# Modulated-norm trunk with convolution branch, sigmoid attention branch and gated output

A Trainium2 kernel in Tile, and a series of changes to it. Each change is traced through the code, then its result is given.

The kernel normalises and modulates the input in four 512-column chunks, held in SBUF as high and low parts `hT(g)`, so that each product with them is three TensorE matmuls (as in `mm3`). It then forms query, key and value groups, the gated convolution and the gate blocks, and parks the results in DRAM tiles such as `qst_d`, `ga_d` and `cv_d`. Attention runs over 80 units (head, `rc`, `g`) in steps of four; each step interleaves scores, transposes, value matmuls, the remaining dense blocks from `filler()` and, near the end, the output phase `y_tiles`. Pools give each tag a fixed number of slots, and Tile derives the waits that the data needs from the accesses in trace order. From `pin[0] = True` to `pin[0] = False`, the TensorE instructions also keep their program order.

## The inputs

The reference program's inputs, by name, type and shape:

~~~text
x: float32 [1, 2048, 1024]
c: float32 [1, 1024]
w_ada: float32 [1, 1024, 3072]
b_ada: float32 [1, 3072]
norm_g: float32 [1, 1024]
w_in: float32 [1, 1024, 5632]
q_gain: float32 [1, 64]
k_gain: float32 [1, 64]
w_dw: float32 [1, 31, 512]
b_dw: float32 [1, 512]
ln_g: float32 [1, 512]
ln_b: float32 [1, 512]
w_conv_out: float32 [1, 512, 1024]
w_sb_out: float32 [1, 512, 1024]
w_out: float32 [1, 1024, 1024]
~~~

## The kernel

This version passes the check below. Parts that the changes do not touch are left out, as marked.

~~~python
from contextlib import ExitStack
import concourse.bass as bass
import concourse.tile as tile
from concourse import mybir
from concourse.masks import make_identity
from concourse._compat import with_exitstack
F32 = mybir.dt.float32
F32R = mybir.dt.float32r
BF16 = mybir.dt.bfloat16
I32 = mybir.dt.int32
AF = mybir.ActivationFunctionType
ALU = mybir.AluOpType
AX = mybir.AxisListType
PSUM = bass.MemoryType.PSUM
DRAM = bass.MemoryType.DRAM
P = 128
SEQ = 2048
D = 1024
KC = D // P
CH = 512
NCH = SEQ // CH
NTB = SEQ // P
DC = 512
JC = DC // P
CW = 31
NH = 8
HD = 64
EPS = 1e-6
MAGIC = 0x5F3759DF
NXT = 8
NWA = 3
RATE = 4
NP = 3
LATE = 600
B_GLU_A, B_GLU_B, B_GA = 0, 4, 8
B_GB, B_MA, B_MB = 24, 28, 36
def f(ap):
    return ap.bitcast(F32)
@with_exitstack
def trunk_kernel(
    ctx: ExitStack,
    tc: tile.TileContext,
    x_n: bass.AP,
# ... lines 44 to 48 left out
    w_in: bass.AP,
    w_qkv: bass.AP,
    q_gain: bass.AP,
    k_gain: bass.AP,
# ... lines 53 to 55 left out
    ln_b: bass.AP,
    w_cs: bass.AP,
    w_out: bass.AP,
    out_t: bass.AP,
):
    nc = tc.nc
    cp = ctx.enter_context(tc.tile_pool(name="cp", bufs=1))
    dp = ctx.enter_context(tc.tile_pool(name="dp", bufs=1, space=DRAM))
    def dram(name, shape, dt):
        return dp.tile(shape, dt, name=name, tag=name)
    def rsqrt(pool, v, n, tag, pool_eng=False):
        y = pool.tile([P, n], F32, tag=tag + "y", name=tag + "y")
        t = pool.tile([P, n], F32, tag=tag + "t", name=tag + "t")
# ... lines 69 to 85 left out
    def split_into(src, hi, lo, lo_eng=None):
        for o in range(0, 1024, CH):
            s = slice(o, o + CH)
            wl = wpa.tile([P, CH], F32, tag="wl", name="wl", bufs=2)
            nc.sync.dma_start(wl, src[:, s])
            nc.scalar.copy(out=hi[:, s], in_=wl)
            (lo_eng or nc.gpsimd).tensor_tensor(out=lo[:, s], in0=wl, in1=f(hi[:, s]),
                                                op=ALU.subtract)
    def load_piece(pool, src):
        hi = pool.tile([P, 1024], F32R, tag="whi", name="whi")
        lo = pool.tile([P, 1024], F32R, tag="wlo", name="wlo")
        split_into(src, hi, lo)
        return hi, lo
    pin = [False]
    def mm(*a, **k):
        i = nc.tensor.matmul(*a, **k)
        if pin[0]:
            tc.keep_in_program_order(i)
    def tr(*a):
        i = nc.tensor.transpose(*a)
        if pin[0]:
            tc.keep_in_program_order(i)
    def mm3(ps, whi, wlo, rhi, rlo, start, stop):
        mm(ps, whi, rhi, start=start, stop=False)
        mm(ps, whi, rlo, start=False, stop=False)
        mm(ps, wlo, rhi, start=False, stop=stop)
    def dense(ps, w, rhs, nk, k0=0):
        whi, wlo = w
        rhi, rlo = rhs
        for kc in range(nk):
            s = slice((k0 + kc) * P, (k0 + kc + 1) * P)
            mm3(ps, whi[:, s], wlo[:, s], rhi[kc], rlo[kc], kc == 0, kc == nk - 1)
    ident = cp.tile([P, P], F32, name="ident")
    make_identity(nc, ident)
    invc = cp.tile([P, 1], F32, name="invc")
# ... lines 121 to 131 left out
    wpa = ctx.enter_context(tc.tile_pool(name="wpa", bufs=2))
    hst = ExitStack()
    hp = hst.enter_context(tc.tile_pool(name="hp", bufs=1))
    hT_ = {}
    def h_tiles(pool, g):
        hT_[g] = tuple([pool.tile([P, CH], F32R, name=f"h{p}{kc}_{g}") for kc in range(KC)]
                       for p in ("hi", "lo"))
    def hT(g):
        return hT_[g]
    ORDER = list(reversed(range(NCH)))
    for g in ORDER[:3]:
        h_tiles(hp, g)
    with ExitStack() as s1:
        sm = s1.enter_context(tc.tile_pool(name="sm1", reuse_waits="tile", bufs=2,
                                           side="right"))
        def load_const(ap, n, name):
            t = sm.tile([P, n], F32, name=name, bufs=1)
            nc.sync.dma_start(t, ap)
            return t
        npiece = [0]
        def piece(src):
            npiece[0] += 1
            return load_piece(wpb if npiece[0] % 3 == 0 else wpa, src)
        def nat_mm(ps, w2, b, half, i, kc, start, stop):
            rh, rl = hT(b)
            t = slice((2 * half + i) * P, (2 * half + i + 1) * P)
            w = slice((kc % 4) * 256, (kc % 4 + 1) * 256)
            wh, wl = w2[kc // 4][0][:, w], w2[kc // 4][1][:, w]
            mm(ps[:, i, :], rh[kc][:, t], wh, start=start, stop=False)
            mm(ps[:, i, :], rh[kc][:, t], wl, start=False, stop=False)
            mm(ps[:, i, :], rl[kc][:, t], wh, start=False, stop=stop)
        def nat_tile(pd, w2, b, half):
            ps = pd.tile([P, 2, 256], F32, tag="pd", name="pd")
            for i in range(2):
                for kc in range(KC):
                    nat_mm(ps, w2, b, half, i, kc, kc == 0, kc == KC - 1)
            return ps
        sq_ = ExitStack()
        qp = sq_.enter_context(tc.tile_pool(name="qp", reuse_waits="tile", bufs=1, side="right"))
        pd = sq_.enter_context(tc.tile_pool(name="pd1", reuse_waits="tile", bufs=5, space=PSUM))
        pt = sq_.enter_context(tc.tile_pool(name="pt1", reuse_waits="tile", bufs=3, space=PSUM))
        mod = sm.tile([P, 24], F32, name="mod", bufs=1)
        gate = cp.tile([P, KC], F32, name="gate")
        def mod_col(j, ca, wa):
            nc.sync.dma_start(wa, w_ada[j])
            nc.vector.scalar_tensor_tensor(out=wa, in0=wa, scalar=1.0, in1=ca,
                                           op0=ALU.mult, op1=ALU.mult,
                                           accum_out=mod[:, j:j + 1])
        todo = []
        deferred = []
        def tick():
            for d in deferred:
                d[0] -= 1
            while deferred and deferred[0][0] <= 0:
                deferred.pop(0)[1]()
            pump(RATE)
        def pump(n):
            with tc.high_priority(offset=-LATE):
                for _ in range(min(n, len(todo))):
                    todo.pop(0)()
        def qk_group(grp, isk, chunks=ORDER, w2=None, ps0=None, eng=nc.gpsimd, tmp=None):
            w2 = w2 or ps0 or [piece(w_qkv[grp, i]) for i in range(2)]
            h4 = (grp % 2) * 4
            dst = kst_d if isk else qst_d
            for b in chunks:
                ssq = sm.tile([P, 4, 4], F32, tag="ssq", name="ssq")
                qn = qp.tile([P, 4, 4, HD], F32, tag="qn", name="qn", bufs=2)
                for half in range(2):
                    tb = slice(2 * half, 2 * half + 2)
                    ps = ps0[half] if ps0 else nat_tile(pd, w2, b, half)
                    nc.scalar.copy(out=qn[:, tb].rearrange("p t h d -> p t (h d)"), in_=ps)
                    if tmp is not None:
                        sq = tmp.tile([P, 8, HD], F32, tag="sqv", name="sqv", bufs=1)
                        qh = qn[:, tb].rearrange("p t h d -> p (t h) d")
                        nc.vector.tensor_tensor(out=sq, in0=qh, in1=qh, op=ALU.mult)
                        nc.vector.tensor_reduce(
                            out=ssq[:, tb].rearrange("p t h -> p (t h)"), in_=sq, axis=AX.X,
                            op=ALU.add)
                    else:
                        sq = qp.tile([P, HD], F32, tag="sqq", name="sqq", bufs=2)
                        for i in range(2):
                            for h in range(4):
                                nc.scalar.activation(
                                    out=sq, in_=qn[:, 2 * half + i, h, :], func=AF.Square,
                                    accum_out=ssq[:, 2 * half + i, h:h + 1])
                    tick()
                v = sm.tile([P, 16], F32, tag="qv", name="qv")
                eng.tensor_scalar(out=v, in0=ssq.rearrange("p t h -> p (t h)"),
                                        scalar1=1.0 / HD, scalar2=EPS,
                                        op0=ALU.mult, op1=ALU.add)
                r = rsqrt(sm, v, 16, "qr", eng is nc.gpsimd)
                q3 = qn.rearrange("p t h d -> p (t h) d")
                eng.tensor_tensor(out=q3, in0=q3,
                                        in1=r.unsqueeze(2).to_broadcast([P, 16, HD]),
                                        op=ALU.mult)
                for pr in range(2):
                    deferred.append([3 + pr, lambda qn=qn, b=b, pr=pr:
                                     transposed(qn, pr, dst, h4, b, isk)])
        def transposed(qn, pr, dst, h4, b, isk):
            if True:
                ps = pt.tile([P, CH], F32, tag="pt", name="pt")
                for t in range(4):
                    tr(
                        ps[:, t * P:(t + 1) * P],
                        qn[:, t, 2 * pr:2 * pr + 2, :].rearrange("p h d -> p (h d)"), ident)
                hi = cvp.tile([P, CH], F32R, tag="qhi", name="qhi", bufs=1)
                lo = cvp.tile([P, CH], F32R, tag="qlo", name="qlo", bufs=1)
                if isk:
                    nc.scalar.mul(hi, ps, gain)
                    nc.vector.scalar_tensor_tensor(out=lo, in0=ps, scalar=gain, in1=f(hi),
                                                   op0=ALU.mult, op1=ALU.subtract)
                else:
                    nc.scalar.copy(out=hi, in_=ps)
                    nc.vector.tensor_tensor(out=lo, in0=ps, in1=f(hi), op=ALU.subtract)
                for i in range(2):
                    hd = slice(i * HD, (i + 1) * HD)
                    dd = dst[h4 + 2 * pr + i][b]
                    nc.sync.dma_start(dd[0:HD], f(hi[hd]))
                    nc.sync.dma_start(dd[HD:P], f(lo[hd]))
        a_s = sm.tile([P, KC], F32, name="a_s", bufs=1)
        b_s = sm.tile([P, KC], F32, name="b_s", bufs=1)
        def xn_pair(tb0, pool, bufs, pool_eng=False):
            ss = sm.tile([P, 2], F32, tag="ss", name="ss")
            xs = []
            for i in range(2):
                xt = pool.tile([P, D], F32, tag="xt", name="xt", bufs=bufs)
                nc.sync.dma_start(xt, x_n[(tb0 + i) * P:(tb0 + i + 1) * P, :])
                sq = pool.tile([P, D], BF16, tag="sq", name="sq", bufs=1)
                nc.scalar.activation(out=sq, in_=xt, func=AF.Square, accum_out=ss[:, i:i + 1])
                xs.append(xt)
            nc.vector.tensor_scalar(out=ss, in0=ss, scalar1=1.0 / D, scalar2=EPS,
                                    op0=ALU.mult, op1=ALU.add)
            r = rsqrt(sm, ss, 2, "nx", pool_eng)
            for i in range(2):
                nc.vector.tensor_scalar(out=xs[i], in0=xs[i], scalar1=r[:, i:i + 1],
                                        scalar2=None, op0=ALU.mult)
            return xs
        def x_block(xs, kc):
            n = len(xs) * P
            ps = pt.tile([P, CH], F32, tag="pt", name="pt")
            for i, xt in enumerate(xs):
                tr(ps[:, i * P:(i + 1) * P], xt[:, kc * P:(kc + 1) * P], ident)
            return ps[:, :n]
        def modulate(src, hf, g, o, kc, act, lo_eng):
            t = slice(o, o + src.shape[1])
            hi, lo = (h[kc][:, t] for h in hT(g))
            a_, b_ = a_s[:, kc:kc + 1], b_s[:, kc:kc + 1]
            if act[0]:
                nc.scalar.activation(out=hf, in_=src, func=AF.Identity, scale=a_, bias=b_)
            else:
                nc.vector.tensor_scalar(out=hf, in0=src, scalar1=a_, scalar2=b_,
                                        op0=ALU.mult, op1=ALU.add)
            if act[1]:
                nc.scalar.copy(out=hi, in_=hf)
            else:
                nc.vector.tensor_copy(hi, hf)
            lo_eng.tensor_tensor(out=lo, in0=hf, in1=f(hi), op=ALU.subtract)
        def h_half(g, o, pool, bufs):
            xs = xn_pair(4 * g + o, pool, bufs)
            for kc in range(KC):
                hf = pool.tile([P, CH], F32, tag="hf", name="hf", bufs=4)[:, :2 * P]
                modulate(x_block(xs, kc), hf, g, o * P, kc, (1, 0),
                         nc.vector if kc % 4 == 0 else nc.gpsimd)
        with tc.tile_pool(name="hx", reuse_waits="tile", bufs=1) as hx:
            g0 = ORDER[0]
            w2_q1 = [(hx.tile([P, D], F32R, name=f"w1h{i}"), hx.tile([P, D], F32R, name=f"w1l{i}"))
                     for i in range(2)]
            crow = hx.tile([P, D], F32, tag="wa", name="crow", bufs=NWA)[0:1]
            nc.sync.dma_start(crow, c)
            one = sm.tile([1, 1], F32, name="one", bufs=1)
            nc.gpsimd.memset(one, 1.0)
            ca = hx.tile([P, D], F32, name="ca", bufs=1)
            xs = xn_pair(4 * g0, hx, NXT)
            for o in range(0, D, CH):
                s = slice(o, o + CH)
                ps = pt.tile([P, CH], F32, tag="pt", name="pc")
                mm(ps, one.to_broadcast([1, P]), crow[:, s], start=True, stop=True)
                nc.scalar.activation(out=ca[:, s], in_=ps, func=AF.Sigmoid)
                nc.vector.tensor_tensor(out=ca[:, s], in0=ps, in1=ca[:, s], op=ALU.mult)
            xs += xn_pair(4 * g0 + 2, hx, NXT, True)
            ba = load_const(b_ada, 24, "ba")
            ng = load_const(norm_g, KC, "ng")
            ba1 = sm.tile([P, KC], F32, name="ba1", bufs=1)
            nc.vector.tensor_scalar(out=ba1, in0=ba[:, KC:2 * KC], scalar1=1.0, scalar2=None,
                                    op0=ALU.add)
            w2_q0 = []
            qk_ps = [[pd.tile([P, 2, 256], F32, tag="pd", name="pd") for _ in range(2)]
                     for _ in range(2)]
            for kc in range(KC):
                for j in (8 + kc, kc):
                    mod_col(j, ca, hx.tile([P, D], F32, tag="wa", name="wa", bufs=NWA))
                if kc < 2:
                    w2_q0.append(load_piece(wpa, w_qkv[0, kc]))
                elif kc < 4:
                    split_into(w_qkv[1, kc - 2], *w2_q1[kc - 2])
                nc.vector.tensor_tensor(out=b_s[:, kc:kc + 1], in0=mod[:, kc:kc + 1],
                                        in1=ba[:, kc:kc + 1], op=ALU.add)
                nc.vector.scalar_tensor_tensor(out=a_s[:, kc:kc + 1], in0=mod[:, 8 + kc:9 + kc],
                                               scalar=ba1[:, kc:kc + 1], in1=ng[:, kc:kc + 1],
                                               op0=ALU.add, op1=ALU.mult)
                modulate(x_block(xs, kc), hx.tile([P, CH], F32, tag="hf", name="hf", bufs=4),
                         g0, 0, kc, (1, 1),
                         nc.gpsimd if kc < KC - 1 else nc.vector)
                for half in range(2):
                    for i in range(2):
                        nat_mm(qk_ps[0][half], w2_q0, g0, half, i, kc,
                               kc == 0 and i == 0, kc == KC - 1 and i == 1)
            for kc in range(KC):
                for half in range(2):
                    for i in range(2):
                        nat_mm(qk_ps[1][half], w2_q1, g0, half, i, kc,
                               kc == 0 and i == 0, kc == KC - 1 and i == 1)
            for o in (0, 2):
                h_half(ORDER[1], o, hx, NXT)
            qk_group(0, False, ORDER[:1], ps0=qk_ps[0], eng=nc.vector, tmp=hx)
            qk_group(1, False, ORDER[:1], ps0=qk_ps[1], eng=nc.vector, tmp=hx)
            for o in (0, 2):
                h_half(ORDER[2], o, hx, NXT)
        h0 = hst.enter_context(tc.tile_pool(name="h0", reuse_waits="tile", bufs=1))
        h_tiles(h0, ORDER[3])
        wpb = s1.enter_context(tc.tile_pool(name="wpb", reuse_waits="tile", bufs=1))
        with tc.tile_pool(name="hz", reuse_waits="tile", bufs=1) as hz:
            for o in (0, 2):
                h_half(ORDER[3], o, hz, 4)
            wdw = load_const(w_dw, JC * CW, "wdw")
            bdw = load_const(b_dw, JC, "bdw")
            lng = load_const(ln_g, JC, "lng")
# ... lines 359 to 362 left out
        with tc.tile_pool(name="cvp", reuse_waits="tile", bufs=2, side="right") as cvp:
            HALF = SEQ // 2
            ca = cvp.tile([P, D], F32, name="ca", bufs=1)
            nc.sync.dma_start(ca, c.to_broadcast([P, D]))
            sg = cvp.tile([P, D], F32, tag="accp", name="cs", bufs=1)
            nc.scalar.activation(out=sg, in_=ca, func=AF.Sigmoid)
            nc.vector.tensor_tensor(out=ca, in0=ca, in1=sg, op=ALU.mult)
            def conv_half(j, g, u):
                acc = {}
                w0 = j * CW
                def tap(k):
                    s = CW - 1 - k
                    wk = wdw[:, w0 + k:w0 + k + 1]
                    if k < NP:
                        if k == 0:
                            acc["p"] = cvp.tile([P, HALF], F32, tag="accp", name="accp", bufs=1)
# ... lines 379 to 382 left out
                        for o in range(0, HALF, CH):
                            t = cvp.tile([P, CH], F32, tag="tmp", name="tmp", bufs=1)
                            nc.scalar.mul(t, u[:, s + o:s + o + CH], wk)
                            nc.gpsimd.tensor_tensor(out=acc["p"][:, o:o + CH], in0=t,
                                                    in1=acc["p"][:, o:o + CH], op=ALU.add)
                        return
                    us = u[:, s:s + HALF]
                    if k == NP:
                        acc["v"] = cvp.tile([P, HALF], F32, tag="acc", name="acc")
# ... lines 392 to 397 left out
                def last():
                    if NP:
                        nc.vector.tensor_tensor(out=acc["v"], in0=acc["v"], in1=acc["p"],
                                                op=ALU.add)
                    nc.sync.dma_start(cv_d[j][g], acc["v"])
# ... lines 403 to 412 left out
            def glu(j):
                us = {}
                w = piece(w_in[B_GLU_B + j])
                for g in ORDER:
                    hf_, o = g // 2, (g % 2) * CH
                    if hf_ not in us:
                        us[hf_] = cvp.tile([P, HALF + CW - 1], F32, tag="u", name="u", bufs=4)
                    ps = pd.tile([P, CH], F32, tag="pd", name="pd")
                    dense(ps, w, hT(g), KC)
                    nc.scalar.activation(out=us[hf_][:, o:o + CH], in_=ps, func=AF.Sigmoid)
                    tick()
                w = piece(w_in[B_GLU_A + j])
                nc.gpsimd.memset(us[1][:, HALF:], 0.0)
                for g in ORDER:
                    hf_, o = g // 2, (g % 2) * CH
                    u = us[hf_][:, o:o + CH]
                    ps = pd.tile([P, CH], F32, tag="pd", name="pd")
                    dense(ps, w, hT(g), KC)
                    nc.vector.tensor_tensor(out=u, in0=ps, in1=u, op=ALU.mult)
                    if g % 2 == 0:
                        if hf_ == 0:
                            nc.scalar.copy(out=us[0][:, HALF:], in_=us[1][:, :CW - 1])
                        conv_half(j, hf_, us[hf_])
                    tick()
            def silu_block(blk, dst, after=None):
                w = piece(w_in[blk])
                for g in range(NCH):
                    ps = pd.tile([P, CH], F32, tag="pd", name="pd")
                    dense(ps, w, hT(g), KC)
                    sg = cvp.tile([P, CH], F32, tag="sg", name="sg", bufs=1)
                    nc.scalar.activation(out=sg, in_=ps, func=AF.Sigmoid)
                    nc.vector.tensor_tensor(out=sg, in0=ps, in1=sg, op=ALU.mult)
                    nc.sync.dma_start(dst[g], sg)
                    tick()
            qk_group(0, False, ORDER[1:], w2_q0, eng=nc.vector)
            pin[0] = True
            glu(0)
            for kc in range(KC):
                todo.insert(2 * kc, lambda kc=kc: mod_col(
                    16 + kc, ca, qp.tile([P, D], F32, tag="qn", name="wa", bufs=2)))
            todo.insert(2 * KC, lambda: nc.vector.tensor_tensor(
                out=gate, in0=mod[:, 16:24], in1=ba[:, 16:24], op=ALU.add))
            silu_block(B_GA, ga_d[0])
            glu(1)
            silu_block(B_GA + 1, ga_d[1])
            qk_group(1, False, ORDER[1:])
            glu(2)
            qk_group(2, True)
            glu(3)
            silu_block(B_GA + 2, ga_d[2])
            qk_group(3, True)
            silu_block(B_GA + 3, ga_d[3])
            silu_block(B_GB, gb_d[0])
            while deferred:
                deferred.pop(0)[1]()
            pump(len(todo))
        sq_.close()
        with ExitStack() as sl:
            vp = sl.enter_context(tc.tile_pool(name="vp", reuse_waits="tile", bufs=1,
                                               side="right"))
            lp = sl.enter_context(tc.tile_pool(name="lnp", reuse_waits="tile", bufs=1,
                                               side="right"))
            pd = sl.enter_context(tc.tile_pool(name="pd1b", reuse_waits="tile", bufs=5,
                                               space=PSUM))
            pm = sl.enter_context(tc.tile_pool(name="pm1", reuse_waits="tile", bufs=1,
                                               space=PSUM))
            ones = lp.tile([P, P], F32, name="ones")
            nc.gpsimd.memset(ones, 1.0)
            onesr = lp.tile([P, P], F32R, name="onesr")
            nc.vector.tensor_scalar(out=onesr, in0=ones, scalar1=1.0 / DC, scalar2=None,
                                    op0=ALU.mult)
            def ln_load(g):
                cs = slice((g % 2) * CH, (g % 2 + 1) * CH)
                cv = []
                for j in range(JC):
                    t = lp.tile([P, CH], F32, tag=f"cv{j}", name=f"cv{j}", bufs=2)
                    nc.sync.dma_start(t, cv_d[j][g // 2][:, cs])
                    cv.append(t)
                return cv
            def presum(tiles):
                t1 = lp.tile([P, CH], F32, tag="t1", name="t1")
                t2 = lp.tile([P, CH], F32, tag="t2", name="t2")
                nc.gpsimd.tensor_tensor(out=t1, in0=tiles[0], in1=tiles[1], op=ALU.add)
                nc.vector.tensor_tensor(out=t2, in0=tiles[2], in1=tiles[3], op=ALU.add)
                nc.vector.tensor_tensor(out=t1, in0=t1, in1=t2, op=ALU.add)
                return t1
            def diag(cols):
                dg = lp.tile([P, 4, P], F32, tag="dg", name="dg", bufs=1)
                for i in range(4):
                    nc.vector.tensor_scalar(out=dg[:, i, :], in0=ident, scalar1=cols[:, i:i + 1],
                                            scalar2=None, op0=ALU.mult)
                return dg
            def spread(dg):
                pb_ = pm.tile([P, CH], F32, tag="psb", name="psb")
                for i in range(4):
                    mm(pb_[:, i * P:(i + 1) * P], ones, dg[:, i, :],
                                     start=True, stop=True)
                return pb_
            def mean_in(cv):
                t1 = presum(cv)
                hl = lp.tile([P, 2, CH], F32R, tag="hl", name="hl")
                nc.scalar.copy(out=hl[:, 0, :], in_=t1)
                nc.vector.tensor_tensor(out=hl[:, 1, :], in0=t1, in1=f(hl[:, 0, :]),
                                        op=ALU.subtract)
                return hl
            def ln_all():
# ... lines 519 to 522 left out
                for n_, g in enumerate(ORDER):
                    mub = pm.tile([P, CH], F32, tag="psb", name="mub")
# ... lines 525 to 529 left out
                    for j in range(JC):
                        nc.vector.tensor_tensor(out=cv[j], in0=cv[j], in1=mub, op=ALU.subtract)
                        sq = lp.tile([P, CH], F32, tag=f"sq{j}", name=f"sq{j}")
# ... lines 533 to 538 left out
                    vs = pm.tile([P, 4], F32, tag="pst", name="pst")
                    for i in range(4):
                        mm(vs[:, i:i + 1], t1[:, i * P:(i + 1) * P], invc, start=True, stop=True)
                    va = sm.tile([P, 4], F32, tag="va", name="va")
# ... lines 543 to 549 left out
                    for j in range(JC):
# ... lines 551 to 555 left out
                        gt = lp.tile([P, CH], F32, tag="gt", name="gt")
                        nc.sync.dma_start(gt, ga_d[j][g])
                        sg = lp.tile([P, CH], F32, tag=f"sq{j}", name="lsg")
# ... lines 559 to 567 left out
            def v_group(grp):
                w2 = [piece(w_qkv[grp, i]) for i in range(2)]
                h4 = (grp % 2) * 4
                for b in ORDER:
                    st = vp.tile([P, 4, 4, 2, HD], F32R, tag="st", name="st")
# ... lines 573 to 583 left out
            def gate_b(j):
                w = piece(w_in[B_GB + j])
                for g in ORDER:
                    ps = pd.tile([P, CH], F32, tag="pd", name="pd")
                    dense(ps, w, hT(g), KC)
                    sg = lp.tile([P, CH], F32, tag="vsg", name="vsg", bufs=2)
                    nc.scalar.activation(out=sg, in_=ps, func=AF.Sigmoid)
                    nc.vector.tensor_tensor(out=sg, in0=ps, in1=sg, op=ALU.mult)
                    nc.sync.dma_start(gb_d[j][g], sg)
                    next(ln, None)
# ... lines 594 to 601 left out
    with ExitStack() as s2:
        at = s2.enter_context(tc.tile_pool(name="at", reuse_waits="tile", bufs=1, side="right"))
        pd = s2.enter_context(tc.tile_pool(name="pd2", reuse_waits="tile", bufs=2, space=PSUM))
        pz = s2.enter_context(tc.tile_pool(name="pz", reuse_waits="tile", bufs=2, space=PSUM))
        pw = s2.enter_context(tc.tile_pool(name="pw", reuse_waits="tile", bufs=2, space=PSUM))
        pa = s2.enter_context(tc.tile_pool(name="pa", reuse_waits="tile", bufs=2, space=PSUM))
        sc = []
        for qb in range(4):
            sc.append(at.tile([P, CH + 1], F32, name=f"sc{qb}"))
            nc.vector.memset(sc[qb], 1.0)
        tri = at.tile([P, CH], BF16, name="tri")
# ... lines 613 to 619 left out
        def filler():
            nxt = load_piece(wpa, w_in[blocks[0][0]])
            for i, (blk, dst) in enumerate(blocks):
                whi, wlo = nxt
                for g in range(NCH):
                    ps = pd.tile([P, CH], F32, tag="pd", name="pd")
                    rhi, rlo = hT(g)
                    for kc in range(KC):
                        s = slice(kc * P, (kc + 1) * P)
                        mm3(ps, whi[:, s], wlo[:, s], rhi[kc], rlo[kc], kc == 0, kc == KC - 1)
                        if kc == KC - 1:
                            sg = at.tile([P, CH], F32, tag="fsg", name="fsg", bufs=2)
                            nc.scalar.activation(out=sg, in_=ps, func=AF.Sigmoid)
                            nc.sync.dma_start(dst[g], sg)
                            if g == 0 and i + 1 < len(blocks):
                                nxt = load_piece(wpa, w_in[blocks[i + 1][0]])
                        yield
        kt, vt = {}, {}
        st = {}
        def z_stage(h, rc, g, qb):
            diag = g == rc
            if qb == 0:
                if rc == 0:
                    kt[g] = at.tile([P, CH], F32R, tag=f"kt{g}", name=f"kt{g}")
                    nc.sync.dma_start(f(kt[g]), kst_d[h][g])
                    vt[g] = at.tile([P, 4, P], F32R, tag=f"vt{g}", name=f"vt{g}")
                    nc.sync.dma_start(f(vt[g]), vst_d[h][g])
                if diag:
                    q1 = at.tile([P, CH], F32R, tag="q1", name="q1", bufs=2)
                    q2 = at.tile([P, CH], F32R, tag="q2", name="q2", bufs=2)
# ... lines 650 to 658 left out
            z = pz.tile([P, CH], F32, tag="z", name="z")
            mm(z[:, zlo:], q1[:, qs], kt[g][:, zlo:], start=True, stop=False)
            mm(z[:, zlo:], q2[:, qs], kt[g][:, zlo:], start=False, stop=True)
            w = at.tile([P, CH], F32, tag="w", name="w", bufs=7)
            nc.scalar.activation(out=w[:, lo:], in_=z[:, lo:], func=AF.Sigmoid, scale=HD ** -0.5)
            nc.scalar.activation(out=z[:, lo:], in_=z[:, lo:], func=AF.Sigmoid,
                                 scale=-HD ** -0.5)
            s = sc[qb]
            if not diag:
                nc.vector.tensor_copy(s[:, 0:1], s[:, CH:CH + 1])
                nc.vector.tensor_tensor_scan(
                    out=s[:, 1:], data0=z, data1=w, initial=s[:, 0:1],
                    op0=ALU.mult, op1=ALU.bypass)
            else:
                nc.vector.tensor_tensor_scan(
                    out=s[:, lo + 1:], data0=z[:, lo:], data1=tri[:, :CH - lo], initial=1.0,
                    op0=ALU.mult, op1=ALU.max)
            nc.gpsimd.tensor_tensor(out=w[:, lo:], in0=w[:, lo:], in1=s[:, lo:CH], op=ALU.mult)
            if diag:
                nc.gpsimd.affine_select(
                    out=w[:, lo:lo + P], in_=w[:, lo:lo + P], pattern=[[1, P]],
                    compare_op=ALU.is_gt, fill=0.0, base=0, channel_multiplier=-1)
            s_["w"][g, qb] = w
        def av_stage(h, rc, g, kb, v_):
            diag = g == rc
            s_ = st[h, rc]
            if diag and kb == 3:
                s_["av"] = pa.tile([P, CH], F32, tag="av", name="av")
            av = s_["av"]
            n = (kb + 1) * P if diag else CH
            pT = pw.tile([P, CH], F32, tag="pT", name="pT")
            for qb in range(n // P):
                tr(pT[:, qb * P:(qb + 1) * P],
                                    s_["w"][g, qb][:, kb * P:(kb + 1) * P], ident)
            thi = at.tile([P, CH], F32R, tag="thi", name="thi", bufs=2)
            tlo = at.tile([P, CH], F32R, tag="tlo", name="tlo", bufs=2)
            if n == P:
                nc.gpsimd.memset(f(thi[:, P:2 * P]), 0.0)
                nc.gpsimd.memset(f(tlo[:, P:2 * P]), 0.0)
            with tc.high_priority(offset=200):
                nc.scalar.copy(out=thi[:, :n], in_=pT[:, :n])
                nc.vector.tensor_tensor(out=tlo[:, :n], in0=pT[:, :n], in1=f(thi[:, :n]),
                                        op=ALU.subtract)
            return max(n, 2 * P), av, thi, tlo
        def av_mm(h, rc, g, kb, v_, n, av, thi, tlo):
            mm(av[:, :n], v_[:, kb, :], thi[:, :n],
                             start=(g == rc and kb == 3), stop=False)
            mm(av[:, :n], v_[:, kb, :], tlo[:, :n],
                             start=False, stop=(g == NCH - 1 and kb == 0))
            if g == NCH - 1 and kb == 0:
                lo_, hi_ = slice(0, HD), slice(HD, P)
                a, b = (lo_, hi_) if h % 2 == 0 else (hi_, lo_)
                oc = at.tile([P, CH], F32, tag="fsg", name="oc", bufs=2)
                nc.scalar.copy(out=oc[a], in_=av[b])
                nc.vector.tensor_tensor(out=oc[a], in0=av[a], in1=oc[a], op=ALU.add)
                nc.sync.dma_start(o_d[h // 2][rc][a], oc[a])
        wcs, wo = {}, {}
        def resident(pool, src, name):
            hi = pool.tile([P, 1024], F32R, name=name + "h")
            lo = pool.tile([P, 1024], F32R, name=name + "l")
            split_into(src, hi, lo, nc.vector)
            return hi, lo
        def io(name):
            return yp.tile([P, CH], F32, tag="io", name=name, bufs=4)
        def split_z(o, t):
            nc.scalar.copy(out=t[:, 0, :], in_=o)
            nc.vector.tensor_tensor(out=t[:, 1, :], in0=o, in1=f(t[:, 0, :]), op=ALU.subtract)
        def load_za(ch):
            z = []
            for kc in range(JC):
                t = yp.tile([P, 2, CH], F32R, tag=f"za{kc}", name=f"za{kc}")
                o = io("n")
                nc.sync.dma_start(o, za_d[kc][ch])
                split_z(o, t)
                z.append(t)
            return [t[:, 0, :] for t in z], [t[:, 1, :] for t in z]
        def load_zb(ch):
            z = []
            for kc in range(JC):
                t = yp.tile([P, 2, CH], F32R, tag=f"zb{kc}", name=f"zb{kc}")
                o = io("o")
                gb = io("gb")
                nc.sync.dma_start(o, o_d[kc][ch])
                nc.sync.dma_start(gb, gb_d[kc][ch])
                nc.gpsimd.tensor_tensor(out=o, in0=o, in1=gb, op=ALU.mult)
                split_z(o, t)
                z.append(t)
            return [t[:, 0, :] for t in z], [t[:, 1, :] for t in z]
        def y_tiles(ch, za, zb, psum, y):
            for j in range(KC):
                ma = io("ma")
                mb = io("mb")
                nc.sync.dma_start(ma, ma_d[j][ch])
                nc.sync.dma_start(mb, mb_d[j][ch])
                ps = []
                whi, wlo = wcs[j]
                for i, (rhi, rlo) in enumerate((za, zb)):
                    ps.append(psum("p" + "12"[i]))
                    for kc in range(JC):
                        s = slice((i * JC + kc) * P, (i * JC + kc + 1) * P)
                        mm3(ps[i], whi[:, s], wlo[:, s], rhi[kc], rlo[kc], kc == 0,
                            kc == JC - 1)
                        if i == 0 or kc < JC - 1:
                            yield
                nc.vector.tensor_tensor(out=ma, in0=ps[0], in1=ma, op=ALU.mult)
                nc.vector.tensor_tensor(out=mb, in0=ps[1], in1=mb, op=ALU.mult)
                nc.vector.tensor_tensor(out=ma, in0=ma, in1=mb, op=ALU.add)
                hi = yp.tile([P, CH], F32R, tag=f"yh{j}", name=f"yh{j}")
                lo = yp.tile([P, CH], F32R, tag=f"yl{j}", name=f"yl{j}")
                nc.scalar.copy(out=hi, in_=ma)
                nc.vector.tensor_tensor(out=lo, in0=ma, in1=f(hi), op=ALU.subtract)
                y[0].append(hi)
                y[1].append(lo)
                yield
        def out_tile(ch, j, y, psum):
            ts_ = slice(ch * CH, (ch + 1) * CH)
            xt = io("xt")
            nc.sync.dma_start(xt, x_t[j][:, ts_])
            ps = psum("po")
            dense(ps, wo[j], y, KC)
            nc.vector.scalar_tensor_tensor(out=xt, in0=ps, scalar=gate[:, j:j + 1], in1=xt,
                                           op0=ALU.mult, op1=ALU.add)
            nc.sync.dma_start(out_t[j][:, ts_], xt)
        fill = filler()
        units = [(h, rc, g) for h in range(NH) for rc in range(NCH) for g in range(rc, NCH)]
        NF = 2 * KC * NCH * KC
        LAST = 4 * len(units) - 18
        PRE = 14
        LAG = 4
        nf = ny = 0
        prev = held = ygen = wr = yp = None
        y = ([], [])
        psum = lambda n: pd.tile([P, CH], F32, tag="pd", name=n)
        while nf < PRE:
            next(fill)
            nf += 1
        for n_, u in enumerate(units + [None]):
            r = [None] * 4
            p = prev[0] if prev else None
            def T(kb):
                if p:
                    r[kb] = av_stage(*p, kb, prev[1])
            def AV(kb):
                if p:
                    av_mm(*p, kb, prev[1], *r[kb])
            def others(q, half):
                nonlocal nf, ny, ygen, wr, yp
                while nf < min(NF, PRE + (2 * q + half + 1) * (NF - PRE) // (2 * LAST)):
                    next(fill)
                    nf += 1
                if q == LAST - 8 and not half:
                    wcs[0] = load_piece(wpa, w_cs[0])
                if q == LAST and not half:
                    hst.close()
                    wr = s3.enter_context(tc.tile_pool(name="wr", reuse_waits="tile", bufs=1))
                    yp = s3.enter_context(tc.tile_pool(name="yp", reuse_waits="tile", bufs=1))
                    za = load_za(0)
                    zb = load_zb(0)
                    wcs[1] = load_piece(wpa, w_cs[1])
                    for j in range(2, KC):
                        wcs[j] = resident(wr, w_cs[j], f"wc{j}")
                    ygen = y_tiles(0, za, zb, lambda n: psum(n), y)
                if q >= LAST + LAG:
                    next(ygen)
                    ny += 1
            for i in range(4):
                if u is not None:
                    z_stage(*u, i)
                others(4 * n_ + i, 0)
                if i == 0:
                    if held:
                        av_mm(*held)
                elif i == 1:
                    T(3)
                    T(2)
                elif i == 2:
                    AV(3)
                    T(1)
                others(4 * n_ + i, 1)
                if i == 2:
                    AV(2)
                    T(0)
                elif i == 3:
                    AV(1)
                    held = (*p, 0, prev[1], *r[0]) if p else None
            prev = (u, vt[u[2]]) if u is not None else None
        av_mm(*held)
        while ny % 8:
            next(ygen)
            ny += 1
        pin[0] = False
    with s3:
        wor = s3.enter_context(tc.tile_pool(name="wor", reuse_waits="tile", bufs=1, side="right"))
        pd = s3.enter_context(tc.tile_pool(name="pd3", reuse_waits="tile", bufs=2, space=PSUM))
        psum = lambda n: pd.tile([P, CH], F32, tag=n, name=n, bufs=4 if n == "po" else 2)
# ... lines 854 to 866 left out
def _layout(i):
    import numpy as np
    A = {k: np.asarray(v) for k, v in i.items()}
# ... lines 870 to 893 left out
def kernel(**inputs):
# ... lines 895 to 899 left out
    for name, a in _layout(inputs):
        arrays[f"in_{name}_dram"] = a
        args.append(nc.dram_tensor(f"in_{name}_dram", a.shape, mybir.dt.from_np(a.dtype),
                                   kind="ExternalInput").ap())
    args.append(nc.dram_tensor("out_0_dram", (KC, P, SEQ), F32, kind="ExternalOutput").ap())
# ... lines 905 to 910 left out
~~~

## The check

Each version is built for the chip and then run in the instruction-level simulator with its race detector on. The run must end, and the outputs must be finite and agree with the reference within bounds. A version can fail by a data race (a PSUM bank conflict among them), a semaphore race, a deadlock, NaN or inf, wrong values, a read of memory that it has not written, or a refusal by the build. The simulator fills memory that was never written with NaN and refuses most reads of bytes that still belong to an earlier tile. Tile gives a tile its slot at its first write; tiles of one tag take their slots in the order in which the code first writes them, while other ready work may be reordered; a deadlock over slots is found when the kernel is built.

## Change 1, to the kernel above

~~~diff
--- before.py
+++ after.py
@@ -695,7 +695,7 @@
             if n == P:
                 nc.gpsimd.memset(f(thi[:, P:2 * P]), 0.0)
                 nc.gpsimd.memset(f(tlo[:, P:2 * P]), 0.0)
-            with tc.high_priority(offset=200):
+            with tc.high_priority(offset=80):
                 nc.scalar.copy(out=thi[:, :n], in_=pT[:, :n])
                 nc.vector.tensor_tensor(out=tlo[:, :n], in0=pT[:, :n], in1=f(thi[:, :n]),
                                         op=ALU.subtract)
@@ -746,6 +746,9 @@
             return [t[:, 0, :] for t in z], [t[:, 1, :] for t in z]
         def y_tiles(ch, za, zb, psum, y):
             for j in range(KC):
+                for i in range(2, min(KC, j + 3)):
+                    if i not in wcs:
+                        wcs[i] = resident(wr, w_cs[i], f"wc{i}")
                 ma = io("ma")
                 mb = io("mb")
                 nc.sync.dma_start(ma, ma_d[j][ch])
@@ -782,9 +785,15 @@
         fill = filler()
         units = [(h, rc, g) for h in range(NH) for rc in range(NCH) for g in range(rc, NCH)]
         NF = 2 * KC * NCH * KC
-        LAST = 4 * len(units) - 18
+        LAST = 4 * len(units) - 26
         PRE = 14
         LAG = 4
+        own = [(1.2 if u[1] == u[2] else 1.7) + (2.2 if p[1] == p[2] else 3.4)
+               for u, p in zip(units, units[:1] + units)]
+        share = [max(own) + 20 - own[q // 4] for q in range(LAST)]
+        due = [PRE]
+        for q in range(2 * LAST):
+            due.append(due[-1] + share[q // 2] * (NF - PRE) / (2 * sum(share)))
         nf = ny = 0
         prev = held = ygen = wr = yp = None
         y = ([], [])
@@ -803,7 +812,7 @@
                     av_mm(*p, kb, prev[1], *r[kb])
             def others(q, half):
                 nonlocal nf, ny, ygen, wr, yp
-                while nf < min(NF, PRE + (2 * q + half + 1) * (NF - PRE) // (2 * LAST)):
+                while nf < (int(due[2 * q + half + 1] + 0.001) if q < LAST else NF):
                     next(fill)
                     nf += 1
                 if q == LAST - 8 and not half:
@@ -815,8 +824,6 @@
                     za = load_za(0)
                     zb = load_zb(0)
                     wcs[1] = load_piece(wpa, w_cs[1])
-                    for j in range(2, KC):
-                        wcs[j] = resident(wr, w_cs[j], f"wc{j}")
                     ygen = y_tiles(0, za, zb, lambda n: psum(n), y)
                 if q >= LAST + LAG:
                     next(ygen)
~~~

The change lowers the priority offset of the `thi`/`tlo` copies, starts the output phase eight steps earlier, weights the filler's pacing by attention load, and loads the resident `wcs` pieces inside `y_tiles`. Two things are to be checked: whether every `wcs[j]` is loaded before `mm3` reads it, and whether every `o_d[kc][0]` block is written before `load_zb(0)` reads it.

Iteration `j` of `y_tiles` runs `for i in range(2, min(KC, j + 3))`, so it loads pieces up to j + 2: `wcs[2]` at j = 0 and `wcs[7]` at j = 5. `wcs[0]` is loaded at q = `LAST - 8`, `wcs[1]` at q = `LAST`, and `next(ygen)` first runs at q = `LAST + LAG`. Each `wcs[j]` is in place before `whi, wlo = wcs[j]`.

`units` has 8 × 10 = 80 entries, so `LAST` is now 320 - 26 = 294, which is `n_` = 73, i = 2. There `load_zb(0)` reads `o_d[kc][0]` for all four kc. Head 7 with `rc` = 0 is units 70 to 73, and its output DMA stands in `av_mm` under `g == NCH - 1 and kb == 0`. For unit 73 that call becomes `held` at `n_` = 74, i = 3, and is traced at `n_` = 75, i = 0, where q = 300.

The read comes six steps before the write in trace order, so the read does not wait for the write. Head 7 is odd and owns rows 64 to 127; head 6 has written only rows 0 to 63 of `o_d[3][0]`. Half of that block is loaded unwritten, which on a chip too gives wrong output.

Verdict: it produces NaN or inf.

Result: the version produced NaN or inf.

~~~text
NonfiniteError: o3_0_295 has 32768 nan elements, 50%
~~~

## Change 2, to the kernel above

~~~diff
--- before.py
+++ after.py
@@ -695,10 +695,9 @@
             if n == P:
                 nc.gpsimd.memset(f(thi[:, P:2 * P]), 0.0)
                 nc.gpsimd.memset(f(tlo[:, P:2 * P]), 0.0)
-            with tc.high_priority(offset=200):
-                nc.scalar.copy(out=thi[:, :n], in_=pT[:, :n])
-                nc.vector.tensor_tensor(out=tlo[:, :n], in0=pT[:, :n], in1=f(thi[:, :n]),
-                                        op=ALU.subtract)
+            nc.scalar.copy(out=thi[:, :n], in_=pT[:, :n])
+            nc.vector.tensor_tensor(out=tlo[:, :n], in0=pT[:, :n], in1=f(thi[:, :n]),
+                                    op=ALU.subtract)
             return max(n, 2 * P), av, thi, tlo
         def av_mm(h, rc, g, kb, v_, n, av, thi, tlo):
             mm(av[:, :n], v_[:, kb, :], thi[:, :n],
~~~

The change removes the raised priority around the two instructions in `av_stage` that split `pT` into `thi` and `tlo`, leaving them at their ordinary place in the order. Two things are to be checked: whether every `av_mm` still waits for the `thi` and `tlo` it reads, and whether the two slots each of `pT`, `thi` and `tlo` can be freed under the pinned matmul order.

`av_stage` returns `thi` and `tlo` into `r[kb]`, and `av_mm` hands those same tiles to its two `mm` calls. Their writers are `nc.scalar.copy` and `nc.vector.tensor_tensor`; when `n == P`, two memsets also fill columns 128 to 255, since the matmul reads `max(n, 2 * P)` = 256. Tile takes its waits from these accesses in trace order, and a priority only chooses among ready instructions. Each matmul therefore still waits for every writer.

`pT`, `thi` and `tlo` have two slots each. One unit traces held AV(0) of the unit before, then T(3), T(2), AV(3), T(1), AV(2), T(0), AV(1). T(1) takes the slots of T(3): its copy and subtract free `pT`, and AV(3) frees `thi` and `tlo`. T(0) follows AV(2) in the same way. In the next unit T(3) follows AV(1), and T(2) follows the held AV(0) traced at i == 0.

Every slot release hangs on matmuls that stand earlier in the pinned order, or on a copy and subtract fed by them. No circle of slots can form.

Verdict: it passes the check.

Result: the version passed the check.

## Change 3, on top of change 2

~~~diff
--- before.py
+++ after.py
@@ -27,7 +27,7 @@
 HD = 64
 EPS = 1e-6
 MAGIC = 0x5F3759DF
-NXT = 8
+NXT = 7
 NWA = 3
 RATE = 4
 NP = 3
@@ -286,12 +286,12 @@
             else:
                 nc.vector.tensor_copy(hi, hf)
             lo_eng.tensor_tensor(out=lo, in0=hf, in1=f(hi), op=ALU.subtract)
-        def h_half(g, o, pool, bufs):
+        def h_half(g, o, pool, bufs, on_dve):
             xs = xn_pair(4 * g + o, pool, bufs)
             for kc in range(KC):
-                hf = pool.tile([P, CH], F32, tag="hf", name="hf", bufs=4)[:, :2 * P]
+                hf = pool.tile([P, CH], F32, tag="hf", name="hf", bufs=6)[:, :2 * P]
                 modulate(x_block(xs, kc), hf, g, o * P, kc, (1, 0),
-                         nc.vector if kc % 4 == 0 else nc.gpsimd)
+                         nc.vector if kc in on_dve else nc.gpsimd)
         with tc.tile_pool(name="hx", reuse_waits="tile", bufs=1) as hx:
             g0 = ORDER[0]
             w2_q1 = [(hx.tile([P, D], F32R, name=f"w1h{i}"), hx.tile([P, D], F32R, name=f"w1l{i}"))
@@ -322,14 +322,14 @@
                     mod_col(j, ca, hx.tile([P, D], F32, tag="wa", name="wa", bufs=NWA))
                 if kc < 2:
                     w2_q0.append(load_piece(wpa, w_qkv[0, kc]))
-                elif kc < 4:
-                    split_into(w_qkv[1, kc - 2], *w2_q1[kc - 2])
+                elif kc in (4, 5):
+                    split_into(w_qkv[1, kc - 4], *w2_q1[kc - 4])
                 nc.vector.tensor_tensor(out=b_s[:, kc:kc + 1], in0=mod[:, kc:kc + 1],
                                         in1=ba[:, kc:kc + 1], op=ALU.add)
                 nc.vector.scalar_tensor_tensor(out=a_s[:, kc:kc + 1], in0=mod[:, 8 + kc:9 + kc],
                                                scalar=ba1[:, kc:kc + 1], in1=ng[:, kc:kc + 1],
                                                op0=ALU.add, op1=ALU.mult)
-                modulate(x_block(xs, kc), hx.tile([P, CH], F32, tag="hf", name="hf", bufs=4),
+                modulate(x_block(xs, kc), hx.tile([P, CH], F32, tag="hf", name="hf", bufs=6),
                          g0, 0, kc, (1, 1),
                          nc.gpsimd if kc < KC - 1 else nc.vector)
                 for half in range(2):
@@ -342,17 +342,17 @@
                         nat_mm(qk_ps[1][half], w2_q1, g0, half, i, kc,
                                kc == 0 and i == 0, kc == KC - 1 and i == 1)
             for o in (0, 2):
-                h_half(ORDER[1], o, hx, NXT)
+                h_half(ORDER[1], o, hx, NXT, ())
             qk_group(0, False, ORDER[:1], ps0=qk_ps[0], eng=nc.vector, tmp=hx)
-            qk_group(1, False, ORDER[:1], ps0=qk_ps[1], eng=nc.vector, tmp=hx)
             for o in (0, 2):
-                h_half(ORDER[2], o, hx, NXT)
+                h_half(ORDER[2], o, hx, NXT, (0, 4))
+            qk_group(1, False, ORDER[:1], ps0=qk_ps[1])
         h0 = hst.enter_context(tc.tile_pool(name="h0", reuse_waits="tile", bufs=1))
         h_tiles(h0, ORDER[3])
         wpb = s1.enter_context(tc.tile_pool(name="wpb", reuse_waits="tile", bufs=1))
         with tc.tile_pool(name="hz", reuse_waits="tile", bufs=1) as hz:
             for o in (0, 2):
-                h_half(ORDER[3], o, hz, 4)
+                h_half(ORDER[3], o, hz, 4, (6, 7))
             wdw = load_const(w_dw, JC * CW, "wdw")
             bdw = load_const(b_dw, JC, "bdw")
             lng = load_const(ln_g, JC, "lng")
@@ -745,6 +745,9 @@
             return [t[:, 0, :] for t in z], [t[:, 1, :] for t in z]
         def y_tiles(ch, za, zb, psum, y):
             for j in range(KC):
+                for i in range(2, min(KC, j + 3)):
+                    if i not in wcs:
+                        wcs[i] = resident(wr, w_cs[i], f"wc{i}")
                 ma = io("ma")
                 mb = io("mb")
                 nc.sync.dma_start(ma, ma_d[j][ch])
@@ -784,6 +787,12 @@
         LAST = 4 * len(units) - 18
         PRE = 14
         LAG = 4
+        own = [(1.2 if u[1] == u[2] else 1.7) + (2.2 if p[1] == p[2] else 3.4)
+               for u, p in zip(units, units[:1] + units)]
+        share = [max(own) + 20 - own[q // 4] for q in range(LAST)]
+        due = [PRE]
+        for q in range(2 * LAST):
+            due.append(due[-1] + share[q // 2] * (NF - PRE) / (2 * sum(share)))
         nf = ny = 0
         prev = held = ygen = wr = yp = None
         y = ([], [])
@@ -802,7 +811,7 @@
                     av_mm(*p, kb, prev[1], *r[kb])
             def others(q, half):
                 nonlocal nf, ny, ygen, wr, yp
-                while nf < min(NF, PRE + (2 * q + half + 1) * (NF - PRE) // (2 * LAST)):
+                while nf < (int(due[2 * q + half + 1] + 0.001) if q < LAST else NF):
                     next(fill)
                     nf += 1
                 if q == LAST - 8 and not half:
@@ -814,8 +823,6 @@
                     za = load_za(0)
                     zb = load_zb(0)
                     wcs[1] = load_piece(wpa, w_cs[1])
-                    for j in range(2, KC):
-                        wcs[j] = resident(wr, w_cs[j], f"wc{j}")
                     ygen = y_tiles(0, za, zb, lambda n: psum(n), y)
                 if q >= LAST + LAG:
                     next(ygen)
~~~

The change resizes the `xt` and `hf` rings, moves the `w2_q1` split and the first `qk_group(1)` later, reassigns engines, repaces the filler, and loads `wcs` inside `y_tiles`. Two things are to be checked: whether `qk_ps[1]` keeps its `pd` slots intact until `qk_group` copies them, and whether each `wcs[j]` is loaded before `y_tiles` uses it.

`qk_ps` holds four of the five `pd` slots, one 2 KiB bank each. The second `nat_mm` loop fills `qk_ps[1]` after the split at kc 4 and 5 has written `w2_q1`. It sets start only at `kc == 0 and i == 0`; by the Trainium skill's PSUM page this clears the whole bank's written bits, so the i = 1 columns overwrite first and accumulate afterwards.

From there to `qk_group(1, False, ORDER[:1], ps0=qk_ps[1])`, `h_half` takes PSUM only from `pt`, and `qk_group(0, ...)` uses `ps0`. No `pd` tile is drawn, so both banks stay intact. The `deferred` counts 3 and 4 fall to 1 and 2 over the two ticks, so no `transposed` reaches for `cvp` early. In `hx` one 4 KiB `xt` pays for two 2 KiB `hf`, and seven `xt` slots still hold the first chunk's four. `hz` grows by 4 KiB, but `h0`, `wpb` and `hz` together take 70 KiB where `hx` took 76.

`LAST` is 302. `wcs[0]` comes at q = 294, `wcs[1]` and pool `wr` at q = 302, and `ygen` first advances at q = 306. Iteration j loads up to j + 2, so `wcs[j]` always precedes its use. At q = 302 `while nf <` runs to `NF` = 512 before `hst.close()`.

Verdict: it passes the check.

Result: the version passed the check.

## Change 4, on top of change 2

~~~diff
--- before.py
+++ after.py
@@ -27,7 +27,7 @@
 HD = 64
 EPS = 1e-6
 MAGIC = 0x5F3759DF
-NXT = 8
+NXT = 5
 NWA = 3
 RATE = 4
 NP = 3
@@ -234,8 +234,8 @@
                     tr(
                         ps[:, t * P:(t + 1) * P],
                         qn[:, t, 2 * pr:2 * pr + 2, :].rearrange("p h d -> p (h d)"), ident)
-                hi = cvp.tile([P, CH], F32R, tag="qhi", name="qhi", bufs=1)
-                lo = cvp.tile([P, CH], F32R, tag="qlo", name="qlo", bufs=1)
+                hi = qp.tile([P, CH], F32R, tag="qhi", name="qhi", bufs=1)
+                lo = qp.tile([P, CH], F32R, tag="qlo", name="qlo", bufs=1)
                 if isk:
                     nc.scalar.mul(hi, ps, gain)
                     nc.vector.scalar_tensor_tensor(out=lo, in0=ps, scalar=gain, in1=f(hi),
@@ -286,16 +286,19 @@
             else:
                 nc.vector.tensor_copy(hi, hf)
             lo_eng.tensor_tensor(out=lo, in0=hf, in1=f(hi), op=ALU.subtract)
-        def h_half(g, o, pool, bufs):
+        def h_half(g, o, pool, bufs, hf_bufs):
             xs = xn_pair(4 * g + o, pool, bufs)
             for kc in range(KC):
-                hf = pool.tile([P, CH], F32, tag="hf", name="hf", bufs=4)[:, :2 * P]
+                hf = pool.tile([P, 2 * P], F32, tag="hf", name="hf", bufs=hf_bufs)
                 modulate(x_block(xs, kc), hf, g, o * P, kc, (1, 0),
                          nc.vector if kc % 4 == 0 else nc.gpsimd)
+        sw = ExitStack()
+        w1 = sw.enter_context(tc.tile_pool(name="w1", reuse_waits="tile", bufs=1, side="right"))
+        w2_q1 = [(w1.tile([P, D], F32R, name=f"w1h{i}"), w1.tile([P, D], F32R, name=f"w1l{i}"))
+                 for i in range(2)]
         with tc.tile_pool(name="hx", reuse_waits="tile", bufs=1) as hx:
             g0 = ORDER[0]
-            w2_q1 = [(hx.tile([P, D], F32R, name=f"w1h{i}"), hx.tile([P, D], F32R, name=f"w1l{i}"))
-                     for i in range(2)]
+            raw = [hx.tile([P, CH], F32, name=f"raw{kc}") for kc in range(KC)]
             crow = hx.tile([P, D], F32, tag="wa", name="crow", bufs=NWA)[0:1]
             nc.sync.dma_start(crow, c)
             one = sm.tile([1, 1], F32, name="one", bufs=1)
@@ -329,8 +332,7 @@
                 nc.vector.scalar_tensor_tensor(out=a_s[:, kc:kc + 1], in0=mod[:, 8 + kc:9 + kc],
                                                scalar=ba1[:, kc:kc + 1], in1=ng[:, kc:kc + 1],
                                                op0=ALU.add, op1=ALU.mult)
-                modulate(x_block(xs, kc), hx.tile([P, CH], F32, tag="hf", name="hf", bufs=4),
-                         g0, 0, kc, (1, 1),
+                modulate(raw[kc], raw[kc], g0, 0, kc, (1, 1),
                          nc.gpsimd if kc < KC - 1 else nc.vector)
                 for half in range(2):
                     for i in range(2):
@@ -342,17 +344,25 @@
                         nat_mm(qk_ps[1][half], w2_q1, g0, half, i, kc,
                                kc == 0 and i == 0, kc == KC - 1 and i == 1)
             for o in (0, 2):
-                h_half(ORDER[1], o, hx, NXT)
+                h_half(ORDER[1], o, hx, NXT, 4)
             qk_group(0, False, ORDER[:1], ps0=qk_ps[0], eng=nc.vector, tmp=hx)
             qk_group(1, False, ORDER[:1], ps0=qk_ps[1], eng=nc.vector, tmp=hx)
-            for o in (0, 2):
-                h_half(ORDER[2], o, hx, NXT)
+            h_half(ORDER[2], 0, hx, NXT, 4)
+            qk_group(0, False, ORDER[1:2], w2_q0, eng=nc.vector)
+            h_half(ORDER[2], 2, hx, NXT, 4)
+            qk_group(1, False, ORDER[1:2], w2_q1, eng=nc.vector)
         h0 = hst.enter_context(tc.tile_pool(name="h0", reuse_waits="tile", bufs=1))
         h_tiles(h0, ORDER[3])
+        with tc.tile_pool(name="hz", reuse_waits="tile", bufs=1) as hz:
+            h_half(ORDER[3], 0, hz, 4, 4)
+            qk_group(0, False, ORDER[2:3], w2_q0, eng=nc.vector)
+            h_half(ORDER[3], 2, hz, 4, 4)
+            qk_group(1, False, ORDER[2:3], w2_q1, eng=nc.vector)
+        qk_group(0, False, ORDER[3:], w2_q0, eng=nc.vector)
+        qk_group(1, False, ORDER[3:], w2_q1, eng=nc.vector)
+        sw.close()
         wpb = s1.enter_context(tc.tile_pool(name="wpb", reuse_waits="tile", bufs=1))
-        with tc.tile_pool(name="hz", reuse_waits="tile", bufs=1) as hz:
-            for o in (0, 2):
-                h_half(ORDER[3], o, hz, 4)
+        if True:
             wdw = load_const(w_dw, JC * CW, "wdw")
             bdw = load_const(b_dw, JC, "bdw")
             lng = load_const(ln_g, JC, "lng")
@@ -444,7 +454,6 @@
                     nc.vector.tensor_tensor(out=sg, in0=ps, in1=sg, op=ALU.mult)
                     nc.sync.dma_start(dst[g], sg)
                     tick()
-            qk_group(0, False, ORDER[1:], w2_q0, eng=nc.vector)
             pin[0] = True
             glu(0)
             for kc in range(KC):
@@ -455,7 +464,6 @@
             silu_block(B_GA, ga_d[0])
             glu(1)
             silu_block(B_GA + 1, ga_d[1])
-            qk_group(1, False, ORDER[1:])
             glu(2)
             qk_group(2, True)
             glu(3)
~~~

The change moves `w2_q1` to pool `w1` and `qhi`/`qlo` to `qp`, runs the first two query groups' chunks between the `h_half` calls, and makes the first `modulate` work in place on `raw`. Two things are to be checked: whether `w2_q0` and `w2_q1` stay allocated until their last `qk_group`, and whether each `raw[kc]` holds its transposed block when `modulate` reads it.

`w2_q0` fills both `whi` and both `wlo` slots of `wpa`. The next `piece` call is in `glu(0)`, after `qk_group(0, False, ORDER[3:], w2_q0, eng=nc.vector)`, so those slots are not asked for earlier. `w2_q1` lies in `w1`, and `sw.close()` stands after `qk_group(1, False, ORDER[3:], w2_q1, eng=nc.vector)`. Both weights outlive their last reader.

`raw` is eight tiles declared at the head of `hx`. In the version it starts from, the first argument of this `modulate` was `x_block(xs, kc)`, which transposes four `xt` tiles into a `pt` bank. The new call is `modulate(raw[kc], raw[kc], g0, 0, kc, (1, 1),` and the `x_block` call is gone, so nothing after `xn_pair` reads the first chunk's `xs` and nothing carries them into `raw`.

With `act[0]` = 1, `modulate` begins with `nc.scalar.activation(out=hf, in_=src, func=AF.Identity, scale=a_, bias=b_)`, where `src` and `hf` are both `raw[kc]`. The only writer of `raw[0]` is the instruction that also reads it. At kc = 0 the read meets bytes that no instruction has written; the other seven tiles share the fault. On a chip, `hT(3)` would be built from leftover SBUF bytes.

Verdict: it reads memory that it has not written, or goes out of bounds.

Result: the version read memory that it had not written, or went out of bounds.

~~~text
RuntimeError: Attempt to read data for sbuf tensor raw0_379 (id: 64) accessed memory that's uninitialized
~~~

## Change 5, on top of change 2

~~~diff
--- before.py
+++ after.py
@@ -27,7 +27,7 @@
 HD = 64
 EPS = 1e-6
 MAGIC = 0x5F3759DF
-NXT = 8
+NXT = 5
 NWA = 3
 RATE = 4
 NP = 3
@@ -234,8 +234,8 @@
                     tr(
                         ps[:, t * P:(t + 1) * P],
                         qn[:, t, 2 * pr:2 * pr + 2, :].rearrange("p h d -> p (h d)"), ident)
-                hi = cvp.tile([P, CH], F32R, tag="qhi", name="qhi", bufs=1)
-                lo = cvp.tile([P, CH], F32R, tag="qlo", name="qlo", bufs=1)
+                hi = qp.tile([P, CH], F32R, tag="qhi", name="qhi", bufs=1)
+                lo = qp.tile([P, CH], F32R, tag="qlo", name="qlo", bufs=1)
                 if isk:
                     nc.scalar.mul(hi, ps, gain)
                     nc.vector.scalar_tensor_tensor(out=lo, in0=ps, scalar=gain, in1=f(hi),
@@ -286,16 +286,19 @@
             else:
                 nc.vector.tensor_copy(hi, hf)
             lo_eng.tensor_tensor(out=lo, in0=hf, in1=f(hi), op=ALU.subtract)
-        def h_half(g, o, pool, bufs):
+        def h_half(g, o, pool, bufs, hf_bufs):
             xs = xn_pair(4 * g + o, pool, bufs)
             for kc in range(KC):
-                hf = pool.tile([P, CH], F32, tag="hf", name="hf", bufs=4)[:, :2 * P]
+                hf = pool.tile([P, 2 * P], F32, tag="hf", name="hf", bufs=hf_bufs)
                 modulate(x_block(xs, kc), hf, g, o * P, kc, (1, 0),
                          nc.vector if kc % 4 == 0 else nc.gpsimd)
+        sw = ExitStack()
+        w1 = sw.enter_context(tc.tile_pool(name="w1", reuse_waits="tile", bufs=1, side="right"))
+        w2_q1 = [(w1.tile([P, D], F32R, name=f"w1h{i}"), w1.tile([P, D], F32R, name=f"w1l{i}"))
+                 for i in range(2)]
         with tc.tile_pool(name="hx", reuse_waits="tile", bufs=1) as hx:
             g0 = ORDER[0]
-            w2_q1 = [(hx.tile([P, D], F32R, name=f"w1h{i}"), hx.tile([P, D], F32R, name=f"w1l{i}"))
-                     for i in range(2)]
+            raw = [hx.tile([P, CH], F32, name=f"raw{kc}") for kc in range(KC)]
             crow = hx.tile([P, D], F32, tag="wa", name="crow", bufs=NWA)[0:1]
             nc.sync.dma_start(crow, c)
             one = sm.tile([1, 1], F32, name="one", bufs=1)
@@ -310,6 +313,8 @@
                 nc.vector.tensor_tensor(out=ca[:, s], in0=ps, in1=ca[:, s], op=ALU.mult)
             xs += xn_pair(4 * g0 + 2, hx, NXT, True)
             ba = load_const(b_ada, 24, "ba")
+            for kc in range(KC):
+                nc.scalar.copy(out=raw[kc], in_=x_block(xs, kc))
             ng = load_const(norm_g, KC, "ng")
             ba1 = sm.tile([P, KC], F32, name="ba1", bufs=1)
             nc.vector.tensor_scalar(out=ba1, in0=ba[:, KC:2 * KC], scalar1=1.0, scalar2=None,
@@ -329,8 +334,7 @@
                 nc.vector.scalar_tensor_tensor(out=a_s[:, kc:kc + 1], in0=mod[:, 8 + kc:9 + kc],
                                                scalar=ba1[:, kc:kc + 1], in1=ng[:, kc:kc + 1],
                                                op0=ALU.add, op1=ALU.mult)
-                modulate(x_block(xs, kc), hx.tile([P, CH], F32, tag="hf", name="hf", bufs=4),
-                         g0, 0, kc, (1, 1),
+                modulate(raw[kc], raw[kc], g0, 0, kc, (1, 1),
                          nc.gpsimd if kc < KC - 1 else nc.vector)
                 for half in range(2):
                     for i in range(2):
@@ -342,17 +346,25 @@
                         nat_mm(qk_ps[1][half], w2_q1, g0, half, i, kc,
                                kc == 0 and i == 0, kc == KC - 1 and i == 1)
             for o in (0, 2):
-                h_half(ORDER[1], o, hx, NXT)
+                h_half(ORDER[1], o, hx, NXT, 4)
             qk_group(0, False, ORDER[:1], ps0=qk_ps[0], eng=nc.vector, tmp=hx)
             qk_group(1, False, ORDER[:1], ps0=qk_ps[1], eng=nc.vector, tmp=hx)
-            for o in (0, 2):
-                h_half(ORDER[2], o, hx, NXT)
+            h_half(ORDER[2], 0, hx, NXT, 4)
+            qk_group(0, False, ORDER[1:2], w2_q0, eng=nc.vector)
+            h_half(ORDER[2], 2, hx, NXT, 4)
+            qk_group(1, False, ORDER[1:2], w2_q1, eng=nc.vector)
         h0 = hst.enter_context(tc.tile_pool(name="h0", reuse_waits="tile", bufs=1))
         h_tiles(h0, ORDER[3])
+        with tc.tile_pool(name="hz", reuse_waits="tile", bufs=1) as hz:
+            h_half(ORDER[3], 0, hz, 4, 4)
+            qk_group(0, False, ORDER[2:3], w2_q0, eng=nc.vector)
+            h_half(ORDER[3], 2, hz, 4, 4)
+            qk_group(1, False, ORDER[2:3], w2_q1, eng=nc.vector)
+        qk_group(0, False, ORDER[3:], w2_q0, eng=nc.vector)
+        qk_group(1, False, ORDER[3:], w2_q1, eng=nc.vector)
+        sw.close()
         wpb = s1.enter_context(tc.tile_pool(name="wpb", reuse_waits="tile", bufs=1))
-        with tc.tile_pool(name="hz", reuse_waits="tile", bufs=1) as hz:
-            for o in (0, 2):
-                h_half(ORDER[3], o, hz, 4)
+        if True:
             wdw = load_const(w_dw, JC * CW, "wdw")
             bdw = load_const(b_dw, JC, "bdw")
             lng = load_const(ln_g, JC, "lng")
@@ -444,7 +456,6 @@
                     nc.vector.tensor_tensor(out=sg, in0=ps, in1=sg, op=ALU.mult)
                     nc.sync.dma_start(dst[g], sg)
                     tick()
-            qk_group(0, False, ORDER[1:], w2_q0, eng=nc.vector)
             pin[0] = True
             glu(0)
             for kc in range(KC):
@@ -455,7 +466,6 @@
             silu_block(B_GA, ga_d[0])
             glu(1)
             silu_block(B_GA + 1, ga_d[1])
-            qk_group(1, False, ORDER[1:])
             glu(2)
             qk_group(2, True)
             glu(3)
~~~

The change copies the first chunk's transposed blocks into `raw`, modulates them in place, moves `w2_q1` to `w1` and `qhi`/`qlo` to `qp`, and interleaves query chunks with `h_half`. Two things are to be checked: whether each `qk_group` reads only `hT` chunks whose halves are both written, and whether the two `qn` slots can be freed by the deferred `transposed` calls.

`ORDER` is [3, 2, 1, 0]. `hT(3)` is filled over all 512 columns by the kc loop, from `raw[kc]`, which `nc.scalar.copy(out=raw[kc], in_=x_block(xs, kc))` has written; the five `xt` slots hold the four tiles that it reads. `hT(2)` gets both halves before the first `qk_group`. `ORDER[1:2]` is chunk 2, so the two calls around the second half of chunk 1 read only `hT(2)`. `ORDER[2:3]` is chunk 1, finished before `hz` opens. `ORDER[3:]` is chunk 0, used only after both of its halves. No call reads a half-written chunk.

Each `qk_group` chunk takes one `qn` slot, ticks twice, and then queues transposes with counts 3 and 4. The next call lowers them to 1 and 2, and the call after that fires one in each of its two ticks. So the third call's `qn` needs the first's slot, whose last readers, the two sets of transposes, are traced after its own copies, one at each tick.

Those readers need the first `qn`, a `pt` slot and the single `qhi` and `qlo` slots, now in the already open `qp`. None of these depends on the third `qn`, and `pin[0]` is still False, so TensorE may run them first. The last four fire in the first four ticks of `glu(0)`. `hx` falls from 76 to 60 KiB, which pays for the 16 KiB of `w1`; `qp` grows by 4.

Verdict: it passes the check.

Result: the version passed the check.

## Change 6, on top of change 2

~~~diff
--- before.py
+++ after.py
@@ -234,8 +234,8 @@
                     tr(
                         ps[:, t * P:(t + 1) * P],
                         qn[:, t, 2 * pr:2 * pr + 2, :].rearrange("p h d -> p (h d)"), ident)
-                hi = cvp.tile([P, CH], F32R, tag="qhi", name="qhi", bufs=1)
-                lo = cvp.tile([P, CH], F32R, tag="qlo", name="qlo", bufs=1)
+                hi = qp.tile([P, CH], F32R, tag="qhi", name="qhi", bufs=1)
+                lo = qp.tile([P, CH], F32R, tag="qlo", name="qlo", bufs=1)
                 if isk:
                     nc.scalar.mul(hi, ps, gain)
                     nc.vector.scalar_tensor_tensor(out=lo, in0=ps, scalar=gain, in1=f(hi),
@@ -444,7 +444,6 @@
                     nc.vector.tensor_tensor(out=sg, in0=ps, in1=sg, op=ALU.mult)
                     nc.sync.dma_start(dst[g], sg)
                     tick()
-            qk_group(0, False, ORDER[1:], w2_q0, eng=nc.vector)
             pin[0] = True
             glu(0)
             for kc in range(KC):
~~~

The change allocates `qhi` and `qlo` from `qp` instead of `cvp` and deletes the call `qk_group(0, False, ORDER[1:], w2_q0, eng=nc.vector)` that stood before `glu(0)`. Two things are to be checked: whether `qp` has room for `qhi` and `qlo` beside the pools open with it, and whether every `qst_d` block that attention loads is written first.

`qhi` and `qlo` are 2 KiB each, so `qp` grows from 8.5 to 12.5 KiB. While `hx` is open, the printed large tiles come to 96 KiB in `hp`, 20 in `wpa`, 76 in `hx` and 12.5 in `qp`: 204.5 of the roughly 208 usable that the Trainium skill's SBUF page gives, with narrow tiles in `sm` and `cp` beside them. While `cvp` is open, the 4 KiB merely moves between two open pools. Room does not decide this change.

`transposed` writes `dst[h4 + 2 * pr + i][b]`, so group 0 with `h4` = 0 fills heads 0 to 3, and group 1 fills heads 4 to 7. Groups 2 and 3 have `isk` True and go to `kst_d`. Group 0 now has a single call, over `ORDER[:1]`, which is chunk 3. The deleted call was the only writer of chunks 2, 1 and 0 for heads 0 to 3, twelve blocks in all.

`units` begins with (0, 0, 0). `diag` is true there, so `q1` and `q2` take the queries of head 0, chunk 0 (the loads are among the lines left out), and that `qst_d` block has no writer for any row. The first unit loads memory never written, and a chip would compute scores from stray DRAM contents.

Verdict: it produces NaN or inf.

Result: the version produced NaN or inf.

~~~text
NonfiniteError: qst0_0_99 has 65536 nan elements, 100%
~~~
